# A change to a kernel

A Trainium2 kernel in raw Bass. Each change is traced through the code before it is run; then its result is given, and at the end why.

## The inputs

From the reference program:

~~~python
D_MODEL = 2048
BATCH = 1
SEQ = 256
DEPTH = 1
ML_HEADS = 8
ML_QK_DIM = D_MODEL // 2 // ML_HEADS
ML_V_DIM = D_MODEL // ML_HEADS
ML_QK_WIDTH = ML_HEADS * ML_QK_DIM
ML_WIDTH = ML_HEADS * ML_V_DIM
GATE_SOFTCAP = 15.0
DN_HEADS = 16
DN_HEAD_DIM = D_MODEL // DN_HEADS
DN_WIDTH = DN_HEADS * DN_HEAD_DIM
CONV_WIDTH = 4
CHUNK = 64
NORM_EPS = 1e-6
IN_SIZES = (ML_QK_WIDTH, ML_QK_WIDTH, ML_WIDTH, ML_WIDTH, ML_WIDTH, ML_HEADS, ML_HEADS,
            3 * DN_WIDTH, DN_WIDTH, DN_HEADS, DN_HEADS,
            D_MODEL, D_MODEL)
IN_DIM = sum(IN_SIZES)
OUT_DIM = ML_WIDTH + DN_WIDTH
GRID_W = 64
CTX_LEN = 256
MIX_WIDTH = D_MODEL
DA_HEADS = 8
DA_QK_DIM = 64
DA_V_DIM = 2 * DA_QK_DIM
DA_WIDTH = DA_HEADS * DA_V_DIM
NA_HEADS = 8
NA_HEAD_DIM = 128
NA_WIDTH = NA_HEADS * NA_HEAD_DIM
NA_WIN_ROWS = 8
NA_WIN_COLS = 16
Q_BLOCK = 128
ROPE_BASE = 10000.0
SUBLN_EPS = 1e-5
IN_COLS = 4 * DA_WIDTH + 4 * NA_WIDTH
NA_OFF = 4 * DA_WIDTH
_drawn_inputs = setup_inputs
def setup_inputs(seed=0):
    out = dict(first_inputs(seed))
    for name, value in second_inputs(seed + 1).items():
        if name != "x":
            out[name + "_2"] = value
    return out
def setup_inputs(seed=0):
    import zlib
    import numpy as np
    out = dict(_drawn_inputs(seed))
    spreads = {}
    factors = {'ml_i_bias': 8.0,
     'ml_norm_w': 8.0,
     'dn_norm_w': 4.661,
     'norm_g_2': 8.0,
     'b_mod_2': 4.325,
     'lam_q1_2': 64.0,
     'lam_k1_2': 64.0,
     'lam_q2_2': 6.157,
     'lam_k2_2': 5.509,
     'subln_g_2': 36.472,
     'rpb_2': 8.0,
     'final_g_2': 8.449}
    for name, (base, spread) in spreads.items():
        noise = np.random.default_rng([zlib.crc32(name.encode()), seed]).standard_normal(out[name].shape)
        drawn = base * np.exp(spread * noise) if base else spread * noise
        out[name] = __import__('jax').numpy.asarray(drawn.astype(out[name].dtype))
    for name, factor in factors.items():
        out[name] = (out[name] * factor).astype(out[name].dtype)
    return out
~~~

## The kernel

This version passes the check below. Parts that the changes do not touch are left out, as marked.

~~~python
from collections import namedtuple
from contextlib import ExitStack
import concourse.bass as bass
from concourse import mybir
F32 = mybir.dt.float32
F32R = mybir.dt.float32r
ALU = mybir.AluOpType
ACT = mybir.ActivationFunctionType
AX = mybir.AxisListType.X
T = 256
D = 2048
KT = D // 128
NEG = -1.0e30
KB = 1024
NW, MLW, NG, CV, CC, BM, DNW, SUB, CONV, VCOLS = 0, 16, 32, 48, 64, 80, 128, 129, 130, 322
# ... lines 16 to 27 left out
    for half in range(2):
# ... lines 29 to 32 left out
    for half in range(2):
# ... lines 34 to 59 left out
def end(kind, n):
    return LAST[NUMBER[kind, n]]
class Steps:
    def __init__(self, sem, steps):
        self.sem, self.place, self.count = sem, {s: i for i, s in enumerate(steps)}, 0
        assert len(self.place) == len(steps)
    def at(self, step, k=0):
        return self.sem, k * len(self.place) + self.place[step] + 1
    def inc(self, step, k=0):
        self.count += 1
        assert self.at(step, k)[1] == self.count, (step, k, self.count)
        return self.sem, 1
def timetable():
    plan = {s: [] for s in range(-1, NS)}
    def steps(stage, first, count, rate=1.0):
        for k in range(count):
# ... lines 76 to 87 stand in the diff
            steps("mod", 128 + 18 * g + 2 * i, 1)
        steps("mod", 128 + 18 * g + 17, 1)
    for half in range(2):
        steps(("ml", half), end("mlv", 2 * half + 1) + 1, 7)
# ... lines 92 to 113 left out
def hybrid_program(nc, A, out):
    with ExitStack() as ctx:
        def sb(name, shape, dt=F32):
            return ctx.enter_context(nc.sbuf_tensor(name, shape, dt))
# ... lines 118 to 131 left out
        def pad(n, k):
            return (n, [128, k * 256], F32)
        ident = sb("ident", [128, 128])
        ones = sb("ones", [128, 128])
        mask0 = sb("mask0", [128, 256])
        lmask = sb("lmask", [128, 7, 128])
        perm = sb("perm", [128, 128])
        cosT = sb("cosT", [128, 256])
# ... lines 140 to 148 stand in the diff
        colBe = sb("colBe", [128, 2, 16])
        colNB = sb("colNB", [128, 2, 16])
# ... lines 151 to 169 left out
        U = overlay(32 * KB,
# ... lines 171 to 175 left out
        R = overlay(80 * KB,
                    [("qk", [128, 8, T], F32), ("vv", [128, 4, T], F32),
                     ("yth", [128, 2, 4, T], F32),
                     ("E", [128, 4, 384], F32), ("PT", [128, 4, 384], F32), ("NT", [128, 4, 384], F32),
                     ("NM", [128, 2, 4, 128], F32), ("X", [128, 2, 4, 128], F32),
# ... lines 181 to 189 stand in the diff
                     ("yacc", [128, 2, D], F32)],
                    [("qT", [128, 8, T], F32), ("kT", [128, 8, T], F32), ("vml", [128, 2, D], F32),
                     ("hA", [128, 2, D], F32),
# ... lines 193 to 203 left out
        Z = overlay(16 * KB,
# ... lines 205 to 209 left out
                    [("fg", [128, D], F32), ("gmat", [128, 2, 128], F32)])
        uH, uL, hH, hL = U["uH"], U["uL"], R["hH"], R["hL"]
        oaH, oaL, obH, obL = (U[n] for n in ("oaH", "oaL", "obH", "obL"))
# ... lines 213 to 219 stand in the diff
        OA, qT2, kTaC, vaC, kTbC, vbC = (R[n] for n in ("OA", "qT2", "kTaC", "vaC", "kTbC", "vbC"))
        OB2, SGb, xhat = R["OB2"], R["SGb"], R["xhat"]
        hfin, res, growb = R["hfin"], R["res"], R["growb"]
        wmr, macc, cin, fw = (Z["wm0"], Z["wm1"]), Z["macc"], Z["cin"], Z["fw"]
        E1, E2, att, aT, bias = (Z[n] for n in ("E1", "E2", "att", "aT", "bias"))
        fg, gmat = Z["fg"], Z["gmat"]
        W1, U1, R2 = (E[:, :, 128 * i:128 * i + 128] for i in range(3))
        zth = yth[:, 0, :, :].rearrange("p (a b) t -> p a (b t)", a=2)
        ztmp = yth[:, 1, :, :].rearrange("p (a b) t -> p a (b t)", a=2)
# ... lines 229 to 234 stand in the diff
        out_rows = out.rearrange("b (t p) d -> p (b t) d", p=128)
        rpb = A["rpb_by_offset"]
        mul, add, sub, mx, mn = ALU.mult, ALU.add, ALU.subtract, ALU.max, ALU.min
        def f32(ap):
            return ap.bitcast(F32)
# ... lines 240 to 243 left out
        def half(bank, j):
            return bank[:, 256 * j:256 * j + 256]
        def sem(name):
            return ctx.enter_context(nc.semaphore(name))
        def steps(name, *names):
            return Steps(sem(name), names)
        x_in = [sem(f"x_in{n}") for n in range(4)]
        ident_in, vcol_in, rb_in, wsm_in = (sem(n + "_in") for n in ("ident", "vcol", "rb", "wsm"))
# ... lines 252 to 260 left out
        nx_act = steps("nx_act", "warm", "s0", "s1", "s2", "s3", "sqrt", "x1")
# ... lines 262 to 266 left out
        TU, THB, THA, TCTX, THX, TOA, TOB = 0, 8, 16, 24, 32, 40, 44
        def claim(e, bank, b, freed, *known):
            if bank[b] is not None and bank[b] not in known:
                e.wait_ge(*bank[b])
            bank[b] = freed
# ... lines 272 to 284 left out
        def turn_act(e, base, H, pairs, scale, shift, *free):
            for k in range(pairs):
# ... lines 287 to 290 left out
                for j in range(2):
                    c = 2 * k + j
                    a = e.activation(H[:, c, :], half(SB[k % 4], j), ACT.Identity, scale=scale(c),
                                     bias=shift(c) if shift else 0.0)
                a.then_inc(*tr_act.inc("h", base + k))
                yield
        def turn_dve(e, base, H, L, pairs, scale, shift):
            for k in range(pairs):
# ... lines 299 to 311 left out
                else:
                    for j, name in enumerate(("k", "l")):
                        c = 2 * k + j
# ... lines 315 to 435 stand in the diff
            e.tensor_scalar(colBe[:, :, :], colBe[:, :, :], 1.0, None, add).then_inc(*g_dve.inc("b1"))
            e.wait_ge(*g_dve.at("b1"))
# ... lines 438 to 490 stand in the diff
            e.reciprocal(o, o).then_inc(*says.inc("inv"))
            e.wait_ge(*says.at("inv"))
# ... lines 493 to 521 left out
            e.tensor_scalar(xin[:, 0, :], xin[:, 0, :], st[:, 4:5], None, mul).then_inc(*nx_dve.inc("x0"))
        cond_act = steps("cond_act", "e")
        cond_dve = steps("cond_dve", "a", "r", "s")
        def condition_act(e):
            e.activation(csil[:, :], vcol[:, CV:CV + 32], ACT.Exp, scale=-1.0).then_inc(*cond_act.inc("e"))
            yield
        def condition_dve(e):
# ... lines 529 to 532 left out
            e.reciprocal(csil[:, :], csil[:, :]).then_inc(*cond_dve.inc("r"))
            e.wait_ge(*cond_dve.at("r"))
            e.tensor_tensor(csil[:, :], csil[:, :], vcol[:, CV:CV + 32], mul).then_inc(*cond_dve.inc("s"))
            yield
# ... lines 537 to 556 stand in the diff
            n, kind = divmod(r, 3)
            banks = GB[2 * (r % 2):2 * (r % 2) + 2]
            y, th = yth[:, 0], yth[:, 1]
            e.wait_ge(*slot.at("mm", end("qkv", r)))
            if r == 0:
                e.wait_ge(*init.at("taps"))
            else:
                e.wait_ge(*cv_dve.at("dst", r - 1))
            for j in range(4):
                a = e.activation(y[:, j, :], half(banks[j // 2], j % 2), ACT.Identity,
                                 scale=col(CONV + 144 + 16 * kind + 4 * n + j), bias=0.0)
# ... lines 568 to 573 left out
            if kind < 2:
# ... lines 575 to 582 left out
                for b in range(2):
                    e.activation(sq[:, 2 * b:2 * b + 2, :], SB[2 + b][:, :], ACT.Ln,
                                 bias=eps[:, 0:1]).then_inc(*l2_act.inc(f"ln{b}", m))
# ... lines 586 to 649 left out
        def chain_turns():
# ... lines 651 to 671 stand in the diff
                if h == 0:
                    e.wait_ge(*l2_pool.at("n", 2 * n + 1))
                claim(e, bank, a, qd_dve.at(f"p{h}", n))
                claim(e, bank, a + 1, qd_dve.at(f"p{h}", n), qd_dve.at(f"p{h - 2}", n) if h >= 2 else None)
                e.matmul(SB[a][:, :], qk[:, 4 + h, 0:128], qk[:, h::4, :], start=True, stop=True, skip_group_check=True)
                e.matmul(SB[a + 1][:, 0:256], qk[:, 4 + h, 128:256], qk[:, h::4, 128:256], start=True, stop=True,
                         skip_group_check=True).then_inc(*qd_pe.inc(f"k{h}", n))
# ... lines 679 to 717 left out
            for h in range(4):
                m = e.matmul(SB[0][:, 128 * h:128 * h + 128], XT[:, 0, h, :], vt[:, 0, h, :], start=True, stop=True,
                             skip_group_check=True)
# ... lines 721 to 724 left out
            for h in range(4):
                m = e.matmul(SB[1][:, 128 * h:128 * h + 128], NT[:, h, 128:256], W1[:, h, :], start=True, stop=True,
                             skip_group_check=True)
# ... lines 728 to 731 left out
            for h in range(4):
                m = e.matmul(SB[2][:, 128 * h:128 * h + 128], XT[:, 1, h, :], R2[:, h, :], start=True, stop=True,
                             skip_group_check=True)
            m.then_inc(*qd_pe.inc("u", n))
            claim(e, bank, 3, qd_dve.at("o0", n))
            for h in range(4):
                m = e.matmul(SB[3][:, 128 * h:128 * h + 128], PT[:, h, 0:128], U1[:, h, :], start=True, stop=True,
                             skip_group_check=True)
            m.then_inc(*qd_pe.inc("o0", n))
            yield
            e.wait_ge(*qd_dve.at("U2", n))
            claim(e, bank, 0, qd_dve.at("o1", n))
            for h in range(4):
                o = SB[0][:, 128 * h:128 * h + 128]
                e.matmul(o, PT[:, h, 128:256], U1[:, h, :], start=True, stop=False, skip_group_check=True)
                m = e.matmul(o, PT[:, h, 256:384], U2[:, h, :], start=False, stop=True, skip_group_check=True)
# ... lines 748 to 759 stand in the diff
            for i in range(2):
                e.wait_ge(*qd_pe.at(f"x{i}", n))
                e.activation(X[:, i], SB[2 * i][:, :], ACT.Copy).then_inc(*qd_act.inc(f"x{i}", n))
            yield
            for turn in chain_turns():
                for i, s, l in turn:
                    b = 2 ** l
                    if s == "z" and i:
                        e.wait_ge(*qd_pe.at(f"z{l}1", n))
# ... lines 769 to 781 left out
            e.wait_ge(*qd_pe.at("o1", n))
# ... lines 783 to 789 left out
            e.activation(r, r, ACT.Ln, scale=1.0 / 128, bias=eps[:, 0:1]).then_inc(*qd_act.inc("ln", n))
            e.wait_ge(*qd_act.at("ln", n))
# ... lines 792 to 812 stand in the diff
                a, b = (SB[0], SB[1]) if h % 2 == 0 else (SB[2], SB[3])
                e.wait_ge(*qd_pe.at(f"k{h}", n))
                if h == 0:
                    e.wait_ge(*qd_act.at("E", n))
# ... lines 817 to 838 left out
            be = [colBe[:, i, 4 * n:4 * n + 4].unsqueeze(2).to_broadcast([128, 4, 128]) for i in range(2)]
# ... lines 840 to 842 left out
            e.wait_ge(*qd_pe.at("r", n))
            e.tensor_tensor(R2, four(SB[1]), vt[:, 1], add).then_inc(*qd_dve.inc("R", n))
            yield
            e.wait_ge(*qd_pe.at("u", n))
            e.tensor_tensor(U2[:, :, :], four(SB[2]), be[1], mul).then_inc(*qd_dve.inc("U2", n))
# ... lines 848 to 850 left out
            for i, b in ((0, 3), (1, 0)):
                e.tensor_tensor(OB[:, i, 512 * n:512 * n + 512].rearrange("p (h c) -> p h c", h=4), four(SB[b]),
# ... lines 853 to 858 stand in the diff
            e.wait_ge(*qd_dve.at("p3", n))
# ... lines 860 to 902 left out
        gb_act, yb_dve = steps("gb_act", "t0", "t1"), steps("yb_dve", "y0", "y1")
        def gate_b_act(e, n, banks):
            if n:
                e.wait_ge(*yb_dve.at("y1", n - 1))
            else:
                e.wait_ge(*tr_dve.at("l", THB + 7))
            for i in range(2):
                e.activation(thb[:, i, :], banks[i][:, :], ACT.Tanh, scale=0.5).then_inc(*gb_act.inc(f"t{i}", n))
        def out_b_dve(e, n, banks):
            e.wait_ge(*gb_act.at("t1", n))
            for i in range(2):
                e.scalar_tensor_tensor(out=yacc[:, i, 512 * n:512 * n + 512], in0=thb[:, i, :], scalar=1.0,
                                       in1=banks[i][:, :], op0=add, op1=mul).then_inc(*yb_dve.inc(f"y{i}", n))
# ... lines 916 to 922 stand in the diff
            if kind == "mlv":
                return vml[:, j, 512 * m:512 * m + 512]
            return (qT if kind == "mlq" else kT)[:, 4 * m + 2 * j:4 * m + 2 * j + 2, :]
        def ml_copy_act(e, kind, m, banks):
            e.activation(ml_to(kind, m, 0), banks[0][:, :], ACT.Copy).then_inc(*ml_act.inc("c", ML[kind, m]))
        def ml_copy_dve(e, kind, m, banks):
            e.tensor_copy(ml_to(kind, m, 1), banks[1][:, :]).then_inc(*ml_dve.inc("c", ML[kind, m]))
        def ml_pe(e, bank, hf):
            for k in range(5):
# ... lines 932 to 939 stand in the diff
                    v = [vml[:, i, 256 * h:256 * h + 256] for i in range(2)]
                    e.wait_ge(*mq_dve.at("p", h))
                    claim(e, bank, 2, mv_dve.at("d0", h))
                    claim(e, bank, 3, mv_dve.at("d1", h))
                    for o, l, r, a, b in ((SB[2][:, 0:256], p[:, 0:128], v[0], True, True),
# ... lines 945 to 949 left out
                        m = e.matmul(o, l, r, start=a, stop=b, skip_group_check=True)
                    m.then_inc(*mv_pe.inc("o", h))
# ... lines 952 to 963 stand in the diff
                if k:
                    h = 4 * hf + k - 1
# ... lines 966 to 969 left out
                if k < 4:
                    h = 4 * hf + k
                    e.wait_ge(*mq_dve.at("e", h))
                    e.activation(Em[:, h % 2, :], Em[:, h % 2, :], ACT.Exp).then_inc(*mq_act.inc("x", h))
# ... lines 974 to 978 left out
            e.activation(s, s, ACT.Exp, scale=-0.5).then_inc(*mn_act.inc("rs", hf))
            yield
        def mlstm_dve(e, hf):
            for k in range(5):
# ... lines 983 to 987 left out
                        e.tensor_copy(den[:, i, h:h + 1], SB[2 + i][:, 256:257]).then_inc(*mv_dve.inc(f"d{i}", h))
# ... lines 989 to 1004 stand in the diff
            a, b = 4 * hf, 4 * hf + 4
# ... lines 1006 to 1010 left out
            e.scalar_tensor_tensor(out=x, in0=d, scalar=-1.0, in1=d, op0=mul, op1=mx).then_inc(*mn_dve.inc("ab", hf))
            e.wait_ge(*mn_dve.at("ab", hf))
            e.tensor_tensor(x, x, colEn[:, :, a:b], mx).then_inc(*mn_dve.inc("mx", hf))
            e.wait_ge(*mn_dve.at("mx", hf))
# ... lines 1015 to 1305 left out
        KC = {(u.kind, u.n): k for k, u in enumerate(
# ... lines 1307 to 1836 left out
        def _(e):
# ... lines 1838 to 1843 left out
            stages = {"u": turn_dve(e, TU, uH, uL, 8, lambda c: col(NW + c), None), "gates": gates_dve(e),
# ... lines 1845 to 1856 left out
            for s in range(NS):
# ... lines 1858 to 1860 left out
                take_turns(stages, s)
# ... lines 1862 to 1875 stand in the diff
                if s == end("ga", 0):
                    gate_a_pool(e)
                if s == end("sb", 1):
# ... lines 1879 to 1881 left out
        def _(e):
            bank = [None] * 4
            e.wait_ge(ident_in, 16)
            stages = {"u": turn_pe(e, bank, TU, xin, 8, nx_dve.at("x0"), nx_act.at("x1")), "gates": gates_pe(e, bank),
# ... lines 1886 to 1900 left out
def _constants(np):
    f = np.float32
    ident = np.eye(128, dtype=f)
    s, t = np.arange(128)[:, None], np.arange(256)[None, :]
    mask0 = np.where(t < s, f(NEG), f(0)).astype(f)
# ... lines 1906 to 1925 left out
def kernel(**inputs):
# ... lines 1927 to 1934 left out
    arrays["c_vcol"] = np.ascontiguousarray(np.concatenate([
# ... lines 1936 to 1946 stand in the diff
    off = np.arange(64)[None, :] - np.arange(64)[:, None] + 15
    wide = np.pad(a["rpb_2"][0], ((0, 0), (0, 0), (48, 48)))
    arrays["rpb_by_offset"] = np.ascontiguousarray(wide[:, :, off + 48])
# ... lines 1950 to 1959 left out
~~~

## The check

Each version is built for the chip and then run in the instruction-level simulator with its race detector on. The run must end, and the outputs must be finite and agree with the reference within bounds. A version can fail by a data race, a semaphore race, a deadlock, NaN or inf, wrong values, a read of memory that it has not written, or a refusal by the build. The simulator fills memory that was never written with NaN and refuses most reads of bytes that still belong to an earlier tile.

## Change 1, to the kernel above

~~~diff
--- before.py
+++ after.py
@@ -76,12 +76,13 @@
             plan[first + int(k / rate)].append(stage)
     steps("u", -1, 3, 100)
     steps("u", 0, 5)
-    steps("gates", 5, 23, 1.0)
+    steps("gates", 5, 13, 1.0)
     steps("cond", 60, 2)
     for k in range(12):
         steps(("cv", k), end("qkv", k), 9 if k % 3 < 2 else 6)
     for n in range(4):
-        steps(("quad", n), end("qkv", 3 * n + 2) + 6, 27, 1.2)
+        steps(("quad", n), end("qkv", 3 * n + 2) + 6, 1)
+        steps(("quad", n), end("qkv", 3 * n + 2) + 7, 27, 1.2)
     steps("hb", end("dnz", 3) + 2, 8, 1.2)
     for g in range(12):
         for i in range(8):
@@ -140,9 +141,7 @@
         sinT = sb("sinT", [128, 256])
         nmask = sb("nmask", [128, 64])
         vcol = sb("vcol", [128, VCOLS])
-        rb = sb("rb", [16, 4])
-        rowG = sb("rowG", [16, 256])
-        rowM = sb("rowM", [8, 256])
+        rb = sb("rb", [128, 4])
         colA = sb("colA", [128, 2, 8])
         colEn = sb("colEn", [128, 2, 8])
         colG = sb("colG", [128, 2, 16])
@@ -181,9 +180,9 @@
                      ("XT", [128, 2, 4, 128], F32), ("Yp", [128, 2, 4, 128], F32),
                      ("vt", [128, 2, 4, 128], F32), ("U2", [128, 4, 128], F32),
                      ("sq", [128, 4, T], F32), ("OB", [128, 2, D], F32)],
-                    [pad("p8", 20), ("s_junk", [128, D], F32), ("wsm", [128, KT, 48], F32),
-                     ("wsH", [128, KT, 48], F32R), ("wsL", [128, KT, 48], F32R),
-                     ("gsm", [128, 2, 48], F32), ("rw", [16, 14, 256], F32)],
+                    [pad("p8", 20), ("wsm", [128, KT, 48], F32), ("wsH", [128, KT, 128], F32R),
+                     ("wsL", [128, KT, 128], F32R), ("rw", [128, 12, 256], F32)],
+                    [pad("p9", 31), ("s_junk", [128, D], F32)],
                     [pad("p1", 64), ("xin", [128, 2, D], F32)],
                     [("hH", [128, KT, T], F32R), ("hL", [128, KT, T], F32R), pad("p2", 16),
                      ("thb", [128, 2, 512], F32), ("tmp", [128, 2, 512], F32), pad("p3", 8),
@@ -213,7 +212,7 @@
         kTaX, vaX, kTbX, vbX = (U[n] for n in ("kTaX", "vaX", "kTbX", "vbX"))
         qk, vv, yth, E, PT, NT, NM = (R[n] for n in ("qk", "vv", "yth", "E", "PT", "NT", "NM"))
         X, XT, Yp, vt, U2, sq, OB = (R[n] for n in ("X", "XT", "Yp", "vt", "U2", "sq", "OB"))
-        s_junk, wsm, wsH, wsL, gsm, rw, xin = (R[n] for n in ("s_junk", "wsm", "wsH", "wsL", "gsm", "rw", "xin"))
+        s_junk, wsm, wsH, wsL, rw, xin = (R[n] for n in ("s_junk", "wsm", "wsH", "wsL", "rw", "xin"))
         thb, yacc = R["thb"], R["yacc"]
         qT, kT, vml, hA, mth, mtmp, Em, PTm = (R[n] for n in ("qT", "kT", "vml", "hA", "mth", "mtmp", "Em", "PTm"))
         hres, tha = R["hres"], R["tha"]
@@ -229,6 +228,8 @@
         GB = [ctx.enter_context(nc.psum_tensor(f"GB{i}", [128, 512], F32)) for i in range(4)]
         SB = [ctx.enter_context(nc.psum_tensor(f"SB{i}", [128, 512], F32)) for i in range(4)]
         h1d = nc.dram_tensor("h1_spill", [128, 2, D], F32).ap()
+        rowGd = nc.dram_tensor("decay_rows", [16, 256], F32).ap()
+        rowMd = nc.dram_tensor("maximum_rows", [8, 256], F32).ap()
         weights = {n: A[k].rearrange("a (kt p) c -> p (a kt) c", p=128) for n, k in (
             ("w_in", "w_in"), ("w_out", "w_out"), ("w_in2", "w_in_2"), ("w_out2", "w_out_2"), ("w_mod", "w_mod_2"))}
         x_rows = A["x"].rearrange("b (t p) d -> p (b t) d", p=128)
@@ -315,121 +316,95 @@
                         e.scalar_tensor_tensor(out=L[:, c, :], in0=half(SB[k % 4], j), scalar=scale(c),
                                                in1=f32(H[:, c, :]), op0=mul, op1=sub).then_inc(*tr_dve.inc(name, base + k))
                 yield
-        g_pe = steps("g_pe", "g", "t0", "t1", "t2", "tc")
-        g_act = steps("g_act", "wsH", "g0", "g1", "be", "ti", "tf", "me", "ml", "E", "de", "dl", "A")
-        g_dve = steps("g_dve", "wsL", "b1", "b2", "be", "rb", "ta", "ti", "tf",
-                      "ma", "mb", "mq", "mc", "ms", "mr", "mp", "mo", "f", "B", "A", "M", "rowM", "x",
-                      "da", "db", "dq", "dc", "ds", "dr", "dp", "do", "sp", "na", "g", "rowG",
-                      "colA", "colEn", "colG")
+        IG, FG, EG, BG, AG = slice(0, 8), slice(32, 40), slice(64, 72), slice(64, 80), slice(96, 112)
+        TT, SS, IP, YY, WW, CC_, LL, FF, BB, MM, QQ, GB_ = range(12)
+        zero = steps("zero", "H", "Q", "L")
+        g_pe = steps("g_pe", "g", "tb", "tc")
+        g_act = steps("g_act", "H0", "H1", "t", "gb", "ip", "be", "me", "ml", "A", "E")
+        g_dve = steps("g_dve", "L0", "L1", "rb", "s", "sa", "ma", "b1", "b2", "be", "mb", "mq", "mc", "ms", "mr", "mp", "mo",
+                      "f", "B", "sp", "na", "g", "rowG", "a", "M", "rowM", "x", "colA", "colEn", "colG")
+        rows_out = sem("rows_out")
+        def spread(ap, k):
+            return ap[:, :, 64 * k:64 * k + 64].rearrange("p t (g c) -> p t g c", g=2)[:, :, :, 0:8 + 8 * k]
+        def dense(ap, k):
+            return ap[:, :, 16 * k:16 + 32 * k].rearrange("p t (g c) -> p t g c", g=2)
         def gates_pe(e, bank):
             yield
-            e.wait_ge(*g_dve.at("wsL"))
+            e.wait_ge(*g_dve.at("L1"))
             e.wait_ge(*tr_dve.at("l", TU + 7))
-            for i in range(2):
-                claim(e, bank, i, g_act.at(f"g{i}"))
-                n = 0
-                for k in range(KT):
-                    for a, w in ((uH, wsH), (uL, wsH), (uH, wsL)):
-                        m = e.matmul(SB[i][:, 0:48], a[:, k, 128 * i:128 * i + 128], w[:, k, :],
-                                     start=n == 0, stop=n == 3 * KT - 1, skip_group_check=True)
-                        n += 1
+            claim(e, bank, 0, g_dve.at("sa"))
+            for k in range(KT):
+                for n, (a, w) in enumerate(((uH, wsH), (uL, wsH), (uH, wsL))):
+                    m = e.matmul(SB[0][:, 0:256], w[:, k, :], a[:, k, :], start=k == 0 and n == 0,
+                                 stop=k == KT - 1 and n == 2, skip_group_check=True)
             m.then_inc(*g_pe.inc("g"))
             yield
             yield
-            yield
-            e.wait_ge(*g_act.at("g1"))
-            for b, (c, n, freed) in enumerate(((0, 8, g_act.at("ti")), (8, 8, g_act.at("tf")), (32, 16, g_dve.at("ta")))):
-                claim(e, bank, b, freed, g_act.at("g0"), g_act.at("g1"))
-                for i in range(2):
-                    m = e.transpose(SB[b][0:n, 128 * i:128 * i + 128], gsm[:, i, c:c + n], ident[:, :])
-                m.then_inc(*g_pe.inc(f"t{b}"))
-            for _ in range(18):
-                yield
+            e.wait_ge(*g_act.at("gb"))
+            claim(e, bank, 1, g_act.at("be"))
+            for i in range(2):
+                m = e.transpose(SB[1][:, 16 * i:16 * i + 16], rw[BG, GB_, 128 * i:128 * i + 128], ident[BG, BG])
+            m.then_inc(*g_pe.inc("tb"))
+            for _ in range(9):
+                yield
+            e.wait_ge(*g_act.at("E"))
+            e.wait_ge(*zero.at("Q"))
             claim(e, bank, 3, g_dve.at("colG"))
-            e.wait_ge(*g_dve.at("rowG"))
-            e.wait_ge(*g_act.at("E"))
-            for i in range(2):
-                e.transpose(SB[3][:, 16 * i:16 * i + 8], rw[0:8, 9, 128 * i:128 * i + 128], ident[0:8, 0:8])
-                e.transpose(SB[3][:, 32 + 16 * i:40 + 16 * i], rw[0:8, 11, 128 * i:128 * i + 128], ident[0:8, 0:8])
-                m = e.transpose(SB[3][:, 64 + 16 * i:80 + 16 * i], rowG[:, 128 * i:128 * i + 128], ident[0:16, 0:16])
+            for i in range(2):
+                m = e.transpose(SB[3][:, 128 * i:128 * i + 128], rw[:, QQ, 128 * i:128 * i + 128], ident[:, :])
             m.then_inc(*g_pe.inc("tc"))
             yield
         def gates_act(e):
             e.wait_ge(wsm_in, 16)
-            e.activation(wsH[:, :, :], wsm[:, :, :], ACT.Copy).then_inc(*g_act.inc("wsH"))
-            yield
+            e.wait_ge(*zero.at("H"))
+            for k in range(2):
+                e.activation(spread(wsH, k), dense(wsm, k), ACT.Copy).then_inc(*g_act.inc(f"H{k}"))
+            yield
+            yield
+            e.wait_ge(*g_dve.at("rb"))
             e.wait_ge(*g_pe.at("g"))
-            for i in range(2):
-                e.activation(gsm[:, i, :], SB[i][:, 0:48], ACT.Copy).then_inc(*g_act.inc(f"g{i}"))
-            yield
-            yield
-            e.wait_ge(*g_act.at("g1"))
-            e.activation(colBe[:, :, :], gsm[:, :, 16:32], ACT.Exp, scale=-1.0).then_inc(*g_act.inc("be"))
-            yield
-            e.wait_ge(*g_dve.at("rb"))
-            e.wait_ge(*g_pe.at("t1"))
-            e.activation(rw[0:8, 0, :], SB[0][0:8, 0:256], ACT.Tanh, scale=1.0 / 15.0, bias=rb[0:8, 0:1]).then_inc(*g_act.inc("ti"))
-            e.activation(rw[0:8, 1, :], SB[1][0:8, 0:256], ACT.Tanh, scale=1.0 / 15.0, bias=rb[0:8, 1:2]).then_inc(*g_act.inc("tf"))
-            yield
-            yield
+            e.activation(rw[:, TT, :], SB[0][:, 0:256], ACT.Tanh, scale=1.0 / 15.0, bias=rb[:, 0:1]).then_inc(*g_act.inc("t"))
+            e.activation(rw[BG, GB_, :], SB[0][BG, 0:256], ACT.Copy).then_inc(*g_act.inc("gb"))
+            e.wait_ge(*g_act.at("t"))
+            e.activation(rw[FG, IP, :], rw[IG, TT, :], ACT.Copy, scale=15.0).then_inc(*g_act.inc("ip"))
+            yield
+            e.wait_ge(*g_pe.at("tb"))
+            e.activation(colBe[:, :, :], SB[1][:, 0:32].rearrange("p (i n) -> p i n", i=2), ACT.Exp,
+                         scale=-1.0).then_inc(*g_act.inc("be"))
             e.wait_ge(*g_dve.at("ma"))
-            e.activation(rw[0:8, 3, :], rw[0:8, 3, :], ACT.Exp, scale=-1.0).then_inc(*g_act.inc("me"))
+            e.activation(rw[:, YY, :], rw[:, YY, :], ACT.Exp, scale=-1.0).then_inc(*g_act.inc("me"))
+            yield
             yield
             yield
             e.wait_ge(*g_dve.at("mb"))
-            e.activation(rw[0:8, 5, :], rw[0:8, 4, :], ACT.Ln).then_inc(*g_act.inc("ml"))
+            e.activation(rw[:, CC_, :], rw[:, WW, :], ACT.Ln).then_inc(*g_act.inc("ml"))
+            e.activation(rb[:, 3:4], rb[:, 3:4], ACT.Exp).then_inc(*g_act.inc("A"))
+            yield
             yield
             yield
             yield
             e.wait_ge(*g_dve.at("x"))
-            e.activation(rw[0:8, 11, :], rw[0:8, 11, :], ACT.Exp, scale=-1.0).then_inc(*g_act.inc("E"))
-            yield
-            yield
-            yield
-            yield
-            e.wait_ge(*g_dve.at("da"))
-            e.activation(rw[:, 3, :], rw[:, 3, :], ACT.Exp, scale=-1.0).then_inc(*g_act.inc("de"))
-            yield
-            yield
-            e.wait_ge(*g_dve.at("db"))
-            e.activation(rw[:, 5, :], rw[:, 4, :], ACT.Ln).then_inc(*g_act.inc("dl"))
-            yield
+            e.wait_ge(*zero.at("Q"))
+            e.activation(rw[EG, QQ, :], rw[FG, BB, :], ACT.Exp, scale=-1.0).then_inc(*g_act.inc("E"))
+            yield
+        def gates_dve(e):
+            def r(k):
+                return rw[:, k, :]
+            e.wait_ge(*zero.at("L"))
+            for k in range(2):
+                e.wait_ge(*g_act.at(f"H{k}"))
+                e.tensor_tensor(spread(wsL, k), dense(wsm, k), f32(spread(wsH, k)), sub).then_inc(*g_dve.inc(f"L{k}"))
             e.wait_ge(rb_in, 16)
-            e.activation(rb[:, 3:4], rb[:, 3:4], ACT.Exp).then_inc(*g_act.inc("A"))
-            yield
-            yield
-            yield
-            yield
-        def log1p_dve(e, t, r, x, dst):
-            a, b, c = r(3), r(4), r(5)
-            e.scalar_tensor_tensor(out=a, in0=x, scalar=-1.0, in1=x, op0=mul, op1=mx).then_inc(*g_dve.inc(t + "a"))
-            yield
-            yield
-            e.wait_ge(*g_act.at(t + "e"))
-            e.tensor_scalar(b, a, 1.0, None, add).then_inc(*g_dve.inc(t + "b"))
-            yield
-            yield
-            e.wait_ge(*g_act.at(t + "l"))
-            e.tensor_scalar(dst, b, 1.0, None, ALU.is_equal).then_inc(*g_dve.inc(t + "q"))
-            e.wait_ge(*g_dve.at(t + "q"))
-            e.tensor_tensor(c, c, dst, add).then_inc(*g_dve.inc(t + "c"))
-            e.wait_ge(*g_dve.at(t + "c"))
-            e.scalar_tensor_tensor(out=dst, in0=b, scalar=-1.0, in1=dst, op0=add, op1=add).then_inc(*g_dve.inc(t + "s"))
-            e.wait_ge(*g_dve.at(t + "s"))
-            e.reciprocal(dst, dst).then_inc(*g_dve.inc(t + "r"))
-            yield
-            e.wait_ge(*g_dve.at(t + "r"))
-            e.tensor_tensor(c, c, dst, mul).then_inc(*g_dve.inc(t + "p"))
-            e.wait_ge(*g_dve.at(t + "p"))
-            e.tensor_tensor(dst, c, a, mul).then_inc(*g_dve.inc(t + "o"))
-        def gates_dve(e):
-            def r8(k):
-                return rw[0:8, k, :]
-            def r16(k):
-                return rw[:, k, :]
-            e.wait_ge(*g_act.at("wsH"))
-            e.tensor_tensor(wsL[:, :, :], wsm[:, :, :], f32(wsH[:, :, :]), sub).then_inc(*g_dve.inc("wsL"))
-            yield
+            e.tensor_scalar(rb[:, 0:1], rb[:, 0:1], 1.0 / 15.0, None, mul).then_inc(*g_dve.inc("rb"))
+            yield
+            yield
+            e.wait_ge(*g_act.at("t"))
+            e.tensor_scalar(r(SS), r(TT), 15.0, None, mul).then_inc(*g_dve.inc("s"))
+            e.wait_ge(*g_dve.at("s"))
+            e.wait_ge(*g_act.at("gb"))
+            e.tensor_scalar(rw[AG, SS, :], SB[0][AG, 0:256], rb[AG, 2:3], None, add).then_inc(*g_dve.inc("sa"))
+            e.wait_ge(*g_dve.at("sa"))
+            e.scalar_tensor_tensor(out=r(YY), in0=r(SS), scalar=-1.0, in1=r(SS), op0=mul, op1=mx).then_inc(*g_dve.inc("ma"))
             yield
             yield
             e.wait_ge(*g_act.at("be"))
@@ -438,53 +413,63 @@
             e.reciprocal(colBe[:, :, :], colBe[:, :, :]).then_inc(*g_dve.inc("b2"))
             e.wait_ge(*g_dve.at("b2"))
             e.tensor_scalar(colNB[:, :, :], colBe[:, :, :], -1.0, None, mul).then_inc(*g_dve.inc("be"))
-            yield
-            e.wait_ge(rb_in, 16)
-            e.tensor_scalar(rb[:, 0:2], rb[:, 0:2], 1.0 / 15.0, None, mul).then_inc(*g_dve.inc("rb"))
-            e.wait_ge(*g_pe.at("t2"))
-            e.tensor_scalar(r16(2), SB[2][0:16, 0:256], rb[:, 2:3], None, add).then_inc(*g_dve.inc("ta"))
-            e.wait_ge(*g_act.at("ti"))
-            e.tensor_scalar(r8(0), r8(0), 15.0, None, mul).then_inc(*g_dve.inc("ti"))
-            e.wait_ge(*g_act.at("tf"))
-            e.tensor_scalar(r8(1), r8(1), 15.0, None, mul).then_inc(*g_dve.inc("tf"))
-            yield
-            e.wait_ge(*g_dve.at("tf"))
-            yield from log1p_dve(e, "m", r8, r8(1), r8(6))
+            e.wait_ge(*g_act.at("me"))
+            e.tensor_scalar(r(WW), r(YY), 1.0, None, add).then_inc(*g_dve.inc("mb"))
+            yield
+            yield
+            e.wait_ge(*g_act.at("ml"))
+            e.tensor_scalar(r(LL), r(WW), 1.0, None, ALU.is_equal).then_inc(*g_dve.inc("mq"))
+            e.wait_ge(*g_dve.at("mq"))
+            e.tensor_tensor(r(CC_), r(CC_), r(LL), add).then_inc(*g_dve.inc("mc"))
+            e.wait_ge(*g_dve.at("mc"))
+            e.scalar_tensor_tensor(out=r(LL), in0=r(WW), scalar=-1.0, in1=r(LL), op0=add, op1=add).then_inc(*g_dve.inc("ms"))
+            e.wait_ge(*g_dve.at("ms"))
+            e.reciprocal(r(LL), r(LL)).then_inc(*g_dve.inc("mr"))
+            yield
+            e.wait_ge(*g_dve.at("mr"))
+            e.tensor_tensor(r(CC_), r(CC_), r(LL), mul).then_inc(*g_dve.inc("mp"))
+            e.wait_ge(*g_dve.at("mp"))
+            e.tensor_tensor(r(LL), r(CC_), r(YY), mul).then_inc(*g_dve.inc("mo"))
+            yield
             e.wait_ge(*g_dve.at("mo"))
-            e.scalar_tensor_tensor(out=r8(7), in0=r8(1), scalar=0.0, in1=r8(6), op0=mn, op1=sub).then_inc(*g_dve.inc("f"))
+            e.scalar_tensor_tensor(out=rw[FG, FF, :], in0=rw[FG, SS, :], scalar=0.0, in1=rw[FG, LL, :], op0=mn,
+                                   op1=sub).then_inc(*g_dve.inc("f"))
             e.wait_ge(*g_dve.at("f"))
-            e.tensor_tensor_scan(out=r8(8), data0=r8(7), data1=r8(7), initial=0.0, op0=add,
+            e.tensor_tensor_scan(out=rw[FG, BB, :], data0=rw[FG, FF, :], data1=rw[FG, FF, :], initial=0.0, op0=add,
                                  op1=ALU.bypass).then_inc(*g_dve.inc("B"))
-            yield
-            e.wait_ge(*g_dve.at("B"))
-            e.tensor_tensor(r8(9), r8(0), r8(8), sub).then_inc(*g_dve.inc("A"))
-            e.wait_ge(*g_dve.at("A"))
-            e.tensor_tensor_scan(out=r8(10), data0=r8(9), data1=r8(9), initial=0.0, op0=mx,
-                                 op1=ALU.bypass).then_inc(*g_dve.inc("M"))
-            e.wait_ge(*g_dve.at("M"))
-            e.tensor_scalar(rowM[:, :], r8(10), -1.0, None, mul).then_inc(*g_dve.inc("rowM"))
-            e.tensor_tensor(r8(11), r8(8), r8(10), add).then_inc(*g_dve.inc("x"))
-            yield
-            yield
-            yield
-            yield from log1p_dve(e, "d", r16, r16(2), r16(12))
-            e.wait_ge(*g_dve.at("do"))
-            e.scalar_tensor_tensor(out=r16(12), in0=r16(2), scalar=0.0, in1=r16(12), op0=mx, op1=add).then_inc(*g_dve.inc("sp"))
+            e.scalar_tensor_tensor(out=rw[AG, FF, :], in0=rw[AG, SS, :], scalar=0.0, in1=rw[AG, LL, :], op0=mx,
+                                   op1=add).then_inc(*g_dve.inc("sp"))
             e.wait_ge(*g_act.at("A"))
             e.tensor_scalar(rb[:, 3:4], rb[:, 3:4], -1.0, None, mul).then_inc(*g_dve.inc("na"))
             e.wait_ge(*g_dve.at("na"))
-            e.tensor_scalar(r16(12), r16(12), rb[:, 3:4], None, mul).then_inc(*g_dve.inc("g"))
+            e.tensor_scalar(rw[AG, FF, :], rw[AG, FF, :], rb[AG, 3:4], None, mul).then_inc(*g_dve.inc("g"))
+            yield
             e.wait_ge(*g_dve.at("g"))
-            e.tensor_tensor_scan(out=rowG[:, :], data0=r16(12), data1=r16(12), initial=0.0, op0=add,
+            e.wait_ge(*zero.at("Q"))
+            e.tensor_tensor_scan(out=rw[AG, QQ, :], data0=rw[AG, FF, :], data1=rw[AG, FF, :], initial=0.0, op0=add,
                                  op1=ALU.bypass).then_inc(*g_dve.inc("rowG"))
-            yield
+            e.wait_ge(*g_act.at("ip"))
+            e.tensor_tensor(rw[FG, QQ, :], rw[FG, IP, :], rw[FG, BB, :], sub).then_inc(*g_dve.inc("a"))
+            e.wait_ge(*g_dve.at("a"))
+            e.tensor_tensor_scan(out=rw[FG, MM, :], data0=rw[FG, QQ, :], data1=rw[FG, QQ, :], initial=0.0, op0=mx,
+                                 op1=ALU.bypass).then_inc(*g_dve.inc("M"))
+            e.wait_ge(*g_dve.at("M"))
+            e.tensor_scalar(rw[FG, IP, :], rw[FG, MM, :], -1.0, None, mul).then_inc(*g_dve.inc("rowM"))
+            e.tensor_tensor(rw[FG, BB, :], rw[FG, BB, :], rw[FG, MM, :], add).then_inc(*g_dve.inc("x"))
             yield
             yield
             e.wait_ge(*g_pe.at("tc"))
-            s3 = SB[3][:, 0:96].rearrange("p (a i n) -> p a i n", a=3, i=2)
-            e.tensor_copy(colA[:, :, :], s3[:, 0, :, 0:8]).then_inc(*g_dve.inc("colA"))
-            e.tensor_copy(colEn[:, :, :], s3[:, 1, :, 0:8]).then_inc(*g_dve.inc("colEn"))
-            e.tensor_copy(colG[:, :, :], s3[:, 2, :, :]).then_inc(*g_dve.inc("colG"))
+            s3 = SB[3][:, 0:256].rearrange("p (i n) -> p i n", i=2)
+            e.tensor_copy(colA[:, :, :], s3[:, :, FG]).then_inc(*g_dve.inc("colA"))
+            e.tensor_copy(colEn[:, :, :], s3[:, :, EG]).then_inc(*g_dve.inc("colEn"))
+            e.tensor_copy(colG[:, :, :], s3[:, :, AG]).then_inc(*g_dve.inc("colG"))
+            yield
+        def gates_pool(e):
+            for _ in range(10):
+                yield
+            e.wait_ge(*g_dve.at("rowM"))
+            e.dma_start(rowGd, rw[AG, QQ, :]).then_inc(rows_out, 16)
+            e.dma_start(rowMd, rw[FG, IP, :]).then_inc(rows_out, 16)
             yield
         def newton_dve(e, says, o, v, w, root):
             e.wait_ge(*root)
@@ -537,20 +522,21 @@
         cv_act = steps("cv_act", "y", "t")
         cv_dve = steps("cv_dve", *[f"{j}{sh}" for j in range(4) for sh in (1, 2, 3)], "dst")
         l2_pe, l2_act, l2_pool = steps("l2_pe", "s"), steps("l2_act", "sq", "ln0", "ln1", "ex"), steps("l2_pool", "n")
-        qd_pe = steps("qd_pe", "tv0", "tv1", "rg0", "rg1", "k0", "k1", "k2", "k3", "x0", "x1",
+        qd_pe = steps("qd_pe", "tv0", "tv1", "k0", "k1", "k2", "k3", "x0", "x1",
                       *[f"{'yzt'[k % 3]}{k // 3 + 1}{i}" for m in range(18) for i, k in ((0, m), (1, m - 1)) if 0 <= k < 17],
                       "w", "r", "u", "o0", "o1")
         qd_act = steps("qd_act", "vt0", "vt1", "E", "x0", "x1",
                        *[f"{'yzt'[k % 3]}{k // 3 + 1}{i}" for m in range(18) for i, k in ((0, m), (1, m - 1))
                          if 0 <= k < 17 and (k % 3 == 2 or (k % 3 == 1 and i == 1))],
                        "W", "q", "ln", "rs")
-        qd_dve = steps("qd_dve", "e1", "e3", "p0", "p1", "p2", "p3",
+        qd_dve = steps("qd_dve", "ea", "eb", "p0", "p1", "p2", "p3",
                        *[f"{'yzt'[k % 3]}{k // 3 + 1}{i}" for m in range(18) for i, k in ((0, m), (1, m - 1))
                          if 0 <= k < 17 and (k % 3 == 0 or (k % 3 == 1 and i == 0))],
                        "U", "R", "U2", "o0", "o1")
         qd_pool = steps("qd_pool", "m0", "a0", "m1", "a1", "n10", "n11",
                         *[f"{s}{k // 3 + (1 if s == 'f' else 2)}{i}" for m in range(18) for i, k in ((0, m), (1, m - 1))
                           if 0 <= k < 17 and k % 3 == 0 for s in ("fn" if k < 15 else "f")])
+        rowG_in, rowM_in = sem("rowG_in"), sem("rowM_in")
         def taken(kind, n):
             return vv[:, :, :] if kind == 2 else qk[:, 4 * kind:4 * kind + 4, :]
         def conv_act(e, r):
@@ -651,21 +637,13 @@
             for m in range(18):
                 yield [(i, "yzt"[k % 3], k // 3 + 1) for i, k in ((0, m), (1, m - 1)) if 0 <= k < 17]
         def quad_pe(e, bank, n):
+            yield
             e.wait_ge(*cv_dve.at("dst", 3 * n + 2))
             for i in range(2):
                 claim(e, bank, i, qd_act.at(f"vt{i}", n))
                 for h in range(4):
                     m = e.transpose(SB[i][:, 128 * h:128 * h + 128], vv[:, h, 128 * i:128 * i + 128], ident[:, :])
                 m.then_inc(*qd_pe.inc(f"tv{i}", n))
-            if n == 0:
-                e.wait_ge(*g_dve.at("rowG"))
-            for b in range(2):
-                claim(e, bank, 2 + b, qd_dve.at(f"e{2 * b + 1}", n))
-                for j in range(2):
-                    h = 4 * n + 2 * b + j
-                    m = e.matmul(half(SB[2 + b], j), ident[0:16, h:h + 1].to_broadcast([16, 128]), rowG[:, :],
-                                 start=True, stop=True, skip_group_check=True)
-                m.then_inc(*qd_pe.inc(f"rg{b}", n))
             yield
             for h in range(4):
                 a = 0 if h % 2 == 0 else 2
@@ -748,12 +726,13 @@
             m.then_inc(*qd_pe.inc("o1", n))
             yield
         def quad_act(e, n):
+            yield
             for i in range(2):
                 e.wait_ge(*qd_pe.at(f"tv{i}", n))
                 if i == 0 and n:
                     e.wait_ge(*qd_dve.at("R", n - 1))
                 e.activation(vt[:, i], SB[i][:, :], ACT.Copy).then_inc(*qd_act.inc(f"vt{i}", n))
-            e.wait_ge(*qd_dve.at("e3", n))
+            e.wait_ge(*qd_dve.at("eb", n))
             e.activation(E[:, :, :], E[:, :, :], ACT.Exp).then_inc(*qd_act.inc("E", n))
             for _ in range(4):
                 yield
@@ -792,21 +771,20 @@
             e.activation(r, r, ACT.Exp, scale=-0.5).then_inc(*qd_act.inc("rs", n))
             yield
         def quad_dve(e, n):
+            yield
             if n == 0:
                 e.wait_ge(*g_dve.at("colG"))
                 e.wait_ge(mask_in, 16)
-            else:
-                e.wait_ge(*qd_dve.at("o1", n - 1))
-            for b in range(2):
-                e.wait_ge(*qd_pe.at(f"rg{b}", n))
-                for j in range(2):
-                    h = 2 * b + j
-                    g0, g1 = (colG[:, i, 4 * n + h:4 * n + h + 1] for i in range(2))
-                    s = half(SB[2 + b], j)
-                    e.scalar_tensor_tensor(out=E[:, h, 0:256], in0=s, scalar=g0, in1=mask0[:, :], op0=sub, op1=add)
-                    v = e.scalar_tensor_tensor(out=E[:, h, 256:384], in0=s[:, 128:256], scalar=g1,
-                                               in1=mask0[:, 0:128], op0=sub, op1=add)
-                v.then_inc(*qd_dve.inc(f"e{2 * b + 1}", n))
+            e.wait_ge(rowG_in, 16 * (n + 1))
+            for h in range(4):
+                v = e.scalar_tensor_tensor(out=E[:, h, 256:384], in0=E[:, h, 128:256],
+                                           scalar=colG[:, 1, 4 * n + h:4 * n + h + 1], in1=mask0[:, 0:128], op0=sub, op1=add)
+            v.then_inc(*qd_dve.inc("ea", n))
+            e.wait_ge(*qd_dve.at("ea", n))
+            for h in range(4):
+                v = e.scalar_tensor_tensor(out=E[:, h, 0:256], in0=E[:, h, 0:256],
+                                           scalar=colG[:, 0, 4 * n + h:4 * n + h + 1], in1=mask0[:, :], op0=sub, op1=add)
+            v.then_inc(*qd_dve.inc("eb", n))
             yield
             sc = 128.0 ** -0.5
             for h in range(4):
@@ -853,6 +831,13 @@
                                 r[:, i, :].unsqueeze(2).to_broadcast([128, 4, 128]), mul).then_inc(*qd_dve.inc(f"o{i}", n))
             yield
         def quad_pool(e, n):
+            if n == 0:
+                e.wait_ge(rows_out, 32)
+                e.wait_ge(*g_dve.at("colG"))
+            else:
+                e.wait_ge(*qd_dve.at("o1", n - 1))
+            e.dma_start(E[:, :, 0:256], rowGd[4 * n:4 * n + 4, :].partition_broadcast(128)).then_inc(rowG_in, 16)
+            yield
             yield
             yield
             yield
@@ -916,7 +901,7 @@
         ml_act, ml_dve = steps("ml_act", "c"), steps("ml_dve", "c")
         ML = {(kind, m): k for k, (kind, m) in enumerate(
             (u.kind, u.n) for u in UNITS if u.kind in ("mlq", "mlk", "mlv"))}
-        mq_pe, mq_act, mq_dve = steps("mq_pe", "s"), steps("mq_act", "x"), steps("mq_dve", "e", "p")
+        mq_pe, mq_act, mq_dve = steps("mq_pe", "s"), steps("mq_act", "x"), steps("mq_dve", "ea", "e", "p")
         mv_pe, mv_act, mv_dve = steps("mv_pe", "o"), steps("mv_act", "q0", "q1"), steps("mv_dve", "d0", "d1")
         mn_act, mn_dve = steps("mn_act", "ln", "rs"), steps("mn_dve", "ab", "mx", "inv", "s1", "s2", "x", "h0", "h1")
         def ml_to(kind, m, j):
@@ -932,8 +917,6 @@
                 if k == 0:
                     e.wait_ge(*ml_act.at("c", 4 * hf + 3))
                     e.wait_ge(*ml_dve.at("c", 4 * hf + 3))
-                    if hf == 0:
-                        e.wait_ge(*g_dve.at("rowM"))
                 if k:
                     h = 4 * hf + k - 1
                     p = PTm[:, h % 2]
@@ -952,12 +935,18 @@
                 if k < 4:
                     h = 4 * hf + k
                     claim(e, bank, 0, mq_dve.at("p", h), mq_dve.at("p", h - 1) if k else None)
-                    claim(e, bank, 1, mq_dve.at("e", h))
                     e.matmul(SB[0][:, 0:256], kT[:, h, 0:128], qT[:, h, :], start=True, stop=True, skip_group_check=True)
                     e.matmul(SB[0][:, 256:384], kT[:, h, 128:256], qT[:, h, 128:256], start=True, stop=True,
-                             skip_group_check=True)
-                    e.matmul(SB[1][:, 0:256], ident[0:8, h:h + 1].to_broadcast([8, 128]), rowM[:, :], start=True,
-                             stop=True, skip_group_check=True).then_inc(*mq_pe.inc("s", h))
+                             skip_group_check=True).then_inc(*mq_pe.inc("s", h))
+                yield
+        def mlstm_pool(e, hf):
+            for k in range(4):
+                h = 4 * hf + k
+                if h >= 2:
+                    e.wait_ge(*mq_dve.at("p", h - 2))
+                else:
+                    e.wait_ge(*yb_dve.at("y1", 3))
+                e.dma_start(Em[:, h % 2, 0:256], rowMd[h:h + 1, :].partition_broadcast(128)).then_inc(rowM_in, 16)
                 yield
         def mlstm_act(e, hf):
             for k in range(5):
@@ -989,16 +978,16 @@
                 if k < 4:
                     h = 4 * hf + k
                     m = Em[:, h % 2]
-                    if h >= 2:
-                        e.wait_ge(*mq_dve.at("p", h - 2))
-                    e.wait_ge(*mq_pe.at("s", h))
-                    e.scalar_tensor_tensor(out=m[:, 0:256], in0=SB[1][:, 0:256], scalar=colA[:, 0, h:h + 1],
-                                           in1=mask0[:, :], op0=add, op1=add)
-                    e.scalar_tensor_tensor(out=m[:, 256:384], in0=SB[1][:, 128:256], scalar=colA[:, 1, h:h + 1],
-                                           in1=mask0[:, 0:128], op0=add, op1=add).then_inc(*mq_dve.inc("e", h))
+                    e.wait_ge(rowM_in, 16 * (h + 1))
+                    e.scalar_tensor_tensor(out=m[:, 256:384], in0=m[:, 128:256], scalar=colA[:, 1, h:h + 1],
+                                           in1=mask0[:, 0:128], op0=add, op1=add).then_inc(*mq_dve.inc("ea", h))
+                    e.wait_ge(*mq_dve.at("ea", h))
+                    e.scalar_tensor_tensor(out=m[:, 0:256], in0=m[:, 0:256], scalar=colA[:, 0, h:h + 1],
+                                           in1=mask0[:, :], op0=add, op1=add).then_inc(*mq_dve.inc("e", h))
                     if h >= 2:
                         e.wait_ge(*mv_dve.at("d1", h - 2))
                     e.wait_ge(*mq_act.at("x", h))
+                    e.wait_ge(*mq_pe.at("s", h))
                     e.scalar_tensor_tensor(out=PTm[:, h % 2, :], in0=SB[0][:, 0:384], scalar=128.0 ** -0.5, in1=m,
                                            op0=mul, op1=mul).then_inc(*mq_dve.inc("p", h))
                 yield
@@ -1862,14 +1851,20 @@
             last_dve(e)
         @block.gpsimd
         def _(e):
+            e.memset(f32(wsH[:, :, :]), 0.0).then_inc(*zero.inc("H"))
+            e.memset(rw[:, QQ, :], 0.0).then_inc(*zero.inc("Q"))
             for dst, name, done in ((mask0[:, :], "c_mask0", mask_in), (lmask[:, :, :], "c_lmask", lmask_in),
                                     (perm[:, :], "c_perm", perm_in), (cosT[:, :], "c_cos", cos_in),
                                     (sinT[:, :], "c_sin", sin_in), (nmask[:, :], "c_nmask", nmask_in),
                                     (lamr[:, :, :], "c_lam", lam_in)):
                 e.dma_start(dst, A[name]).then_inc(done, 16)
+            e.wait_ge(*nx_act.at("s3"))
+            e.memset(f32(wsL[:, :, :]), 0.0).then_inc(*zero.inc("L"))
             stages = {"mod": modulate_pool(e), "ctx": context_pool(e), "h1": h1_spill_pool(e), "attb": attend_b_pool(e),
                       "ob": gated_b_pool(e)}
+            stages["gates"] = gates_pool(e)
             stages.update({("cv", r): conv_pool(e, r) for r in range(12)})
+            stages.update({("ml", hf): mlstm_pool(e, hf) for hf in range(2)})
             stages.update({("quad", n): quad_pool(e, n) for n in range(4)})
             take_turns(stages, -1)
             for s in range(NS):
@@ -1936,11 +1931,11 @@
         cols(a["norm_w"], 16), cols(a["ml_norm_w"], 16), cols(a["norm_g_2"], 16), cols(a["c_2"], 16),
         cols(a["c_ctx_2"], 16), cols(a["b_mod_2"], 48), cols(a["dn_norm_w"], 1), cols(a["subln_g_2"], 1),
         cols(a["dn_conv_w"], 192)], axis=1))
-    rb = np.zeros((16, 4), np.float32)
+    rb = np.zeros((128, 4), np.float32)
     rb[0:8, 0] = a["ml_i_bias"][0]
-    rb[0:8, 1] = a["ml_f_bias"][0]
-    rb[:, 2] = a["dn_dt_bias"][0]
-    rb[:, 3] = a["dn_a_log"][0]
+    rb[32:40, 0] = a["ml_f_bias"][0]
+    rb[96:112, 2] = a["dn_dt_bias"][0]
+    rb[96:112, 3] = a["dn_a_log"][0]
     arrays["c_rb"] = rb
     arrays["c_lam"] = np.ascontiguousarray(
         np.stack([a[n][0] for n in ("lam_q1_2", "lam_k1_2", "lam_q2_2", "lam_k2_2")])[None])
~~~

### Trace

1. Hunks, in order.
 - Timetable: `gates` 23 to 13 turns; each `quad` gains one lead turn at `+6`, the other 27 start at `+7`.
 - Buffers: `rb` grows to [128,4]; `rowG` and `rowM` go.
 - Overlay R: `wsH`/`wsL` become 128 columns, `rw` becomes [128,12,256], `s_junk` moves behind `p9`, `gsm` goes.
 - DRAM: `rowGd` and `rowMd` are new.
 - Gates: rewritten on PE, ACT and DVE; new `zero`, `rows_out`, `gates_pool`.
 - Step lists: `qd_pe`, `qd_dve` and `mq_dve` change; `rowG_in` and `rowM_in` are new.
 - Quad: the row broadcast by matmul becomes a DMA into `E`.
 - mLSTM: the broadcast into SB[1] becomes DMAs into `Em` from `mlstm_pool`.
 - gpsimd: three memsets and new stages. Host: `rb` rows move to 0, 32 and 96.

2. Overlay bytes. In the gates layout: `p8` 0-20 KiB, `wsm` 20-23, `wsH` 23-31, `wsL` 31-39, `rw` 39-51. `s_junk` is 31-39, exactly `wsL`. Does the zeroing of `wsL` hit live scratch? gpsimd does `e.wait_ge(*nx_act.at("s3"))` first; the lines that write `s_junk` are left out, but s3 is the last of the four sum steps. `xin` begins at 64 KiB. R stays at 80 KiB.

3. Weight columns. `spread` with k=0 gives columns 0:8 and 32:40; `dense` gives 0:16 in groups of 8. With k=1 they are 64:80 and 96:112 from 16:48. The other columns are zero by memset, ordered by `zero.at("H")` on ACT and `zero.at("L")` on DVE. The product thus writes all 128 partitions of SB[0][:,0:256], one KiB of a bank. It runs as one accumulation group: start only at k=0,n=0, stop at k=15,n=2. Nothing unwritten is read by the tanh over `rw[:, TT, :]`. Whether the builder accepts an F32 memset under an F32R matmul operand is not settled by the Trainium skill.

4. Bank users. ACT reads SB[0] in `t` and `gb`; DVE reads SB[0][AG] after waiting `gb`, so the two engines are never in one bank together. The bank is freed at `sa`, later than both ACT reads. SB[1] is freed at `be`, its only reader. SB[3] is freed at `colG`, its last reader.

5. Order inside the gates. `g_act` increments run H0,H1,t,gb,ip,be,me,ml,A,E; `g_dve` runs L0,L1,rb,s,sa,ma,b1,b2,be,mb,mq,mc,ms,mr,mp,mo,f,B,sp,na,g,rowG,a,M,rowM,x,colA,colEn,colG. Both agree with their lists. A data race on `rw[FG, IP]`? `ip` writes it, `a` waits `ip` and reads it, `rowM` overwrites after waiting `M`, which follows `a`. On `QQ`: zeroed in full, then AG by `rowG`, FG by `a`, EG by `E`; PE waits `E`, which waited `x`, later than the others. Every two-input DVE operation here has inputs in one quadrant. Moves between quadrants are one-input activations from partition 0 to 32 and 32 to 64. The transposes use `rw[BG, ...]` with `ident[BG, BG]`, both from partition 64.

6. Arithmetic. `LL` is log1p(exp(-|x|)); FG takes min(x,0)-LL, AG takes max(x,0)+LL, as before. Unused rows carry 0, so WW is 2 and nothing diverges. `rb[:,3]` is 0 on unused rows, whose exponential is 1.

7. Turns. PE: turn 1 `g`, turn 3 `tb`, turn 12 `tc`. ACT: 0 H, 2 t, 3 be/me, 6 ml, 10 E. DVE: 0 L, 2 ma, 4 mb, 6 mq, 8 f, 9 x, 11 colA. So DVE waits for `tc` at plan step 16 while PE issues it at step 17. Can PE be held before turn 12 by something DVE does after that wait? That needs `end("qkv", k)` and the slot waits; those lines are left out, so a hang here stays possible only.

8. Quad row DMA. `rows_out` gets 16 twice and the pool waits 32, the total, so it cannot be met short. Then `colG` orders the DMA after the last use of `wsm` and `wsH`, which lie under `E` at 20-26 KiB. Later quads wait `o1` of n-1, so each DMA into `E` is issued only after DVE consumed the previous one: `rowG_in` has one DMA in flight, and 16, 32, 48, 64 are unambiguous. DVE does `ea` first (reads columns 128:256, writes 256:384), waits, then `eb` in place. ACT waits `eb`. PE no longer needs SB[2] and SB[3] here; the later claims still wait for whatever held the banks.

9. mLSTM row DMA. `mlstm_pool` for h=0: waits `yb_dve.at("y1", 3)`, issues into `Em[:, 0, 0:256]`, increment 16 on `rowM_in`. h=1: same wait, already true, issues into `Em[:, 1, 0:256]`, increment 16 on the same `rowM_in`. h=2: waits `p` of 0. h=3: waits `p` of 1. h=7: waits `p` of 5.

10. Does anything hold DMA 1 until DMA 0 has landed? The pool only yields between them, and a yield is not a wait at run time. Neither the wait on y1 nor the queue gives it. On the DVE side h=0 does `e.wait_ge(rowM_in, 16 * (h + 1))`, that is 16. The Trainium skill says of DMA that completion of two transfers is not ordered by sharing an engine or queue, and that two in-flight DMAs sharing one semaphore can pass a wait before the first has landed, since 16 engine increments of one and the other mix. So 16 can be met partly by DMA 1, and `ea` of h=0 would read stale `Em`.

11. Middle trip: h=2 is issued after p0, while DMA 1 may still be in flight; DVE waits 32 for h=1, which can be met with increments of DMA 2. Last trip: h=7 follows p5, and DMA 6 (after p4) may be pending, so 112 for h=6 is ambiguous too. The two slots of `Em` use one semaphore, unlike the `x_in` semaphores, which are one per load.

12. Rest of mLSTM. `mq_pe` `s` now sits on the SB[0] matmul and DVE waits it before `PTm`. The `Em` slot is refilled after `p` of h-2, its last reader. `rowMd` is complete because quad 0 waited 32 on the same queue.

13. Weighing: gates arithmetic, banks and the `E` DMA close. The fault met on the printed code is `rowM_in`: two DMAs without order between them and a wait for the first one's 16. Possible but unseen are the early DVE wait for `tc` and a builder objection to the zeroed F32R weights. The forecast is a semaphore race at the first head of the mLSTM; the doubt is whether the detector treats DMAs of one gpsimd queue as ordered.

Verdict before the run: it fails with a semaphore race (chance of passing: 35 in 100).

### Result

The version failed with a semaphore race.

~~~text
SemaphoreRace: DVE (I-5829) waits for semaphore $163 rowM_in >= 16, which can be met by Pool (I-8356) (incremented it to 16) and also by Pool (I-8358) (incremented it to 32): on hardware the wait may pass after either.
~~~

## Trying a fix

Step 10 found this: DVE's I-5829 is the h=0 wait for `rowM_in` ($163) at 16; Pool's I-8356 and I-8358 are the h=0 and h=1 DMAs. One semaphore per `Em` slot cures it. `rows_out` waits for its total, and `rowG_in` holds one DMA in flight.

~~~diff
--- before.py
+++ after.py
@@ -537,5 +537,5 @@
                         *[f"{s}{k // 3 + (1 if s == 'f' else 2)}{i}" for m in range(18) for i, k in ((0, m), (1, m - 1))
                           if 0 <= k < 17 and k % 3 == 0 for s in ("fn" if k < 15 else "f")])
-        rowG_in, rowM_in = sem("rowG_in"), sem("rowM_in")
+        rowG_in, rowM_in = sem("rowG_in"), [sem(f"rowM_in{i}") for i in range(2)]
         def taken(kind, n):
             return vv[:, :, :] if kind == 2 else qk[:, 4 * kind:4 * kind + 4, :]
@@ -947,5 +947,5 @@
                 else:
                     e.wait_ge(*yb_dve.at("y1", 3))
-                e.dma_start(Em[:, h % 2, 0:256], rowMd[h:h + 1, :].partition_broadcast(128)).then_inc(rowM_in, 16)
+                e.dma_start(Em[:, h % 2, 0:256], rowMd[h:h + 1, :].partition_broadcast(128)).then_inc(rowM_in[h % 2], 16)
                 yield
         def mlstm_act(e, hf):
@@ -979,5 +979,5 @@
                     h = 4 * hf + k
                     m = Em[:, h % 2]
-                    e.wait_ge(rowM_in, 16 * (h + 1))
+                    e.wait_ge(rowM_in[h % 2], 16 * (h // 2 + 1))
                     e.scalar_tensor_tensor(out=m[:, 256:384], in0=m[:, 128:256], scalar=colA[:, 1, h:h + 1],
                                            in1=mask0[:, 0:128], op0=add, op1=add).then_inc(*mq_dve.inc("ea", h))
~~~

Each slot receives four DMAs, so its waits are 16, 32, 48 and 64. The DMA for h follows `p` of h-2, which follows that slot's previous wait, so no later increment can meet it. One semaphore more is needed. The remaining doubt is a fault that the race hid, likely in what lay under `Em` before `y1` of 3, since parts of that layout are left out. Chance of passing: 83 in 100.

The patched version passed the check.

The pass confirms that separate semaphores with waits of `16 * (h // 2 + 1)` close the race, and that no second fault showed in this check; the patched version was not run on a chip. The patch cures the fault: both `Em` slots can still fill at once. It gives up one more semaphore and no overlap. The forecast's doubt about what lay under `Em` rested on left-out layout lines.

## Why change 1 failed

The deciding rule is on the DMA page of the Trainium skill: a transfer's count of 16 is made of completions by engines that finish independently, and two DMAs in flight on one semaphore can fill it together before the first has landed. A chip is harmed too: `ea` could read `Em[:, 0, 128:256]` stale. Before the change the row came by matmul into SB[1], ordered by `mq_pe` `s`.

The trace in hindsight. Step 10 decided it and holds, with step 9's list of waits. Step 11's 32 and 112 recount correctly. Step 5's sentence on the transposes fits `tb` only, since `tc` transposes `rw[:, QQ, ...]` with `ident[:, :]`.

Step 2 on the writers of `s_junk`, step 11 on `x_in` being one per load, and step 12 on quad 0 preceding the mLSTM rest on left-out lines. The result settles step 13's doubt for this wait: the checker does not take the increments of these two DMAs of the Pool queue as ordered. Step 7's early `tc` wait and step 3's zeroed F32R weights stand unchanged in the patched version, which passed, so neither trips the build or the simulator.

To carry over. When several DMAs increment one semaphore, as here where they fill two rotating slots, check for each wait every increment that it does not count. Such an increment is safe if it is ordered after the wait, or after the increments that the wait counts. If it is ordered after neither, give the DMAs separate semaphores or add a wait that orders them.
